# A change to a kernel

A Trainium2 kernel in Tile. Each change is traced through the code before it is run; then its result is given, and at the end why.

## The inputs

From the reference program:

~~~python
D_MODEL = 1024
BATCH = 1
SEQ = 1024
DEPTH = 1
DEC_BATCH = 1
DEC_SEQ = 512
PAST_LEN = 128
MIX_WIDTH = D_MODEL
MLA_HEADS = 8
QK_NOPE = 64
QK_ROPE = 32
V_HEAD = 64
MLA_WIDTH = MLA_HEADS * V_HEAD
Q_LORA = 256
KV_LORA = 256
FNET_GROUPS = 4
FNET_WIDTH = MIX_WIDTH - MLA_WIDTH
FNET_GROUP_DIM = FNET_WIDTH // FNET_GROUPS
IN_COLS = Q_LORA + KV_LORA + QK_ROPE + FNET_WIDTH
D_FF = 2816
CONV_W = 3
ROPE_THETA = 10000.0
RMS_EPS = 1e-6
Q_BLOCK = 128
ATTN_SCALE = 1.0 / math.sqrt(QK_NOPE + QK_ROPE)
kernel_name = "hybrid_mla_fnet_convffn_encoder"
_drawn_inputs = setup_inputs
def setup_inputs(seed: int = 0) -> dict:
    key = jax.random.key(seed)
    ks = jax.random.split(key, 20)
    f32 = jnp.float32
    def nrm(k, shape, fan_in):
        return jax.random.normal(k, shape, f32) * (fan_in ** -0.5)
    def gain(k, dim):
        return 1.0 + 0.02 * jax.random.normal(k, (DEPTH, dim), f32)
    return {
        "x_prompt": jax.random.normal(ks[0], (BATCH, SEQ, D_MODEL), f32),
        "x_sample": jax.random.normal(ks[1], (DEC_BATCH, DEC_SEQ, D_MODEL), f32),
        "g_pre_mix": gain(ks[2], D_MODEL),
        "w_in": nrm(ks[3], (DEPTH, D_MODEL, IN_COLS), D_MODEL),
        "g_q": gain(ks[4], Q_LORA),
        "w_uq": nrm(ks[5], (DEPTH, Q_LORA, MLA_HEADS * (QK_NOPE + QK_ROPE)), Q_LORA),
        "g_kv": gain(ks[6], KV_LORA),
        "w_ukv": nrm(ks[7], (DEPTH, KV_LORA, MLA_HEADS * (QK_NOPE + V_HEAD)), KV_LORA),
        "w_fnet": nrm(ks[8], (DEPTH, FNET_GROUPS, FNET_GROUP_DIM, FNET_GROUP_DIM), FNET_GROUP_DIM),
        "w_out": nrm(ks[9], (DEPTH, MIX_WIDTH, D_MODEL), MIX_WIDTH),
        "g_post_mix": gain(ks[10], D_MODEL),
        "g_pre_ffn": gain(ks[11], D_MODEL),
        "w_gate": nrm(ks[12], (DEPTH, D_MODEL, D_FF), D_MODEL),
        "w_up": nrm(ks[13], (DEPTH, D_MODEL, D_FF), D_MODEL),
        "conv_w": nrm(ks[14], (DEPTH, CONV_W, D_FF), CONV_W),
        "conv_b": 0.01 * jax.random.normal(ks[15], (DEPTH, D_FF), f32),
        "w_down": nrm(ks[16], (DEPTH, D_FF, D_MODEL), D_FF),
        "g_post_ffn": gain(ks[17], D_MODEL),
    }
def setup_inputs(seed=0):
    import zlib
    import numpy as np
    out = dict(_drawn_inputs(seed))
    spreads = {}
    factors = {'g_pre_mix': 3.33,
     'g_q': 8.0,
     'g_kv': 8.0,
     'g_post_mix': 3.536,
     'g_pre_ffn': 3.388,
     'conv_b': 22.834,
     'g_post_ffn': 17.762}
    for name, (base, spread) in spreads.items():
        noise = np.random.default_rng([zlib.crc32(name.encode()), seed]).standard_normal(out[name].shape)
        drawn = base * np.exp(spread * noise) if base else spread * noise
        out[name] = __import__('jax').numpy.asarray(drawn.astype(out[name].dtype))
    for name, factor in factors.items():
        out[name] = (out[name] * factor).astype(out[name].dtype)
    return out
~~~

## The kernel

This version passes the check below. Parts that the changes do not touch are left out, as marked.

~~~python
import math
from contextlib import ExitStack
import concourse.bass as bass
import concourse.tile as tile
from concourse import mybir
from concourse.masks import make_identity
from concourse._compat import with_exitstack
F32 = mybir.dt.float32
F32R = mybir.dt.float32r
AF = mybir.ActivationFunctionType
ALU = mybir.AluOpType
AX = mybir.AxisListType
PSUM = bass.MemoryType.PSUM
DRAM = bass.MemoryType.DRAM
P = 128
D = 1024
KT = D // P
S_LONG = 1024
S_SHORT = 512
HEADS = 8
NOPE = 64
ROPE = 32
LORA = 256
GROUPS = 4
D_FF = 2816
NJ = D_FF // P
EPS = 1e-6
ORDER = (7, 0, 1, 2, 3, 4, 5, 6)
ATTN_SCALE = 1.0 / math.sqrt(NOPE + ROPE)
NPG = 51
# ... lines 31 to 42 left out
):
    nc = tc.nc
    w_in, w_uq, w_ukv, w_fnet, w_out = w_in[0], w_uq[0], w_ukv[0], w_fnet[0], w_out[0]
    w_gate, w_up, conv_w, w_down = w_gate[0], w_up[0], conv_w[0], w_down[0]
    sb = ctx.enter_context(tc.tile_pool(name="sb", bufs=1))
    psp = ctx.enter_context(tc.tile_pool(name="psp", bufs=1, space=PSUM))
    dr = ctx.enter_context(tc.tile_pool(name="dr", bufs=1, space=DRAM))
    uid = [0]
    def nm(base):
        uid[0] += 1
        return f"{base}_{uid[0]}"
    def pg(shape, dt, base):
        return sb.tile(shape, dt, tag="pg", bufs=NPG, name=nm(base))
    def small(base, n=1, bufs=8):
        return sb.tile([P, n], F32, tag=f"sm_{base}", bufs=bufs, name=nm(base))
    def ps1(base):
        return psp.tile([P, 512], F32, tag="ps", bufs=4, name=nm(base))
    def ps2(base):
        return psp.tile([P, 1024], F32, tag="ps2", bufs=2, name=nm(base))
    def f32(ap):
        return ap.bitcast(F32)
    mm = nc.tensor.matmul
    def load(dst, src):
        nc.sync.dma_start(dst, src)
    def store(dst, src):
        nc.sync.dma_start(dst, src)
    pending = [[], []]
    def store_later(dst, src):
        pending[1].append((dst, src))
    def flush(keep=0):
        pending[0] += pending[1][:0 if keep else len(pending[1])]
        for dst, src in pending[0]:
            store(dst, src)
        pending[:] = [pending[1] if keep else [], []]
    def split(hi, lo, src, lo_eng=None):
        nc.scalar.copy(hi, src)
        (lo_eng or nc.gpsimd).tensor_tensor(out=lo, in0=src, in1=f32(hi), op=ALU.subtract)
    ident = sb.tile([P, P], F32, name="ident")
    make_identity(nc, ident)
    sel = sb.tile([P, P], F32, name="sel")
    mhalf = sb.tile([P, 2], F32, name="mhalf")
    nc.vector.memset(mhalf, -0.5)
    mone = sb.tile([P, 1], F32, name="mone")
    nc.vector.memset(mone, -1.0)
    par = sb.tile([P, P], F32, name="par")
    first_row = {}
    def load_params(col, entries):
        rows = pg([P, P], F32, "parr")
        row = 0
        for keys, ap, n in entries:
            load(rows[row:row + n, :], ap.rearrange("(k p) -> k p", p=P))
            step = n // len(keys)
            for i, key in enumerate(keys):
                first_row[key] = col + row + i * step
            row += n
        return col, row, rows
    def finish_params(col, row, rows):
        pt0 = ps1("pt0")
        nc.tensor.transpose(pt0[:, 0:row], rows[0:row, :], ident[0:row, 0:row])
        nc.vector.tensor_copy(par[:, col:col + row], pt0[:, 0:row])
    def param(key, i):
        c = first_row[key] + i
        return par[:, c:c + 1]
    def rstd(ss, n, cols=1):
        v = small("v", cols)
        nc.vector.tensor_scalar(out=v, in0=ss, scalar1=1.0 / n, scalar2=EPS, op0=ALU.mult, op1=ALU.add)
        r = small("r", cols)
        nc.gpsimd.tensor_tensor(out=r, in0=v, in1=mhalf[:, 0:cols], op=ALU.pow)
        return r
    def transposed_split(blocks, col, gcol, base):
        pt = ps1(base)
        for b in range(4):
            nc.tensor.transpose(pt[:, b * P:(b + 1) * P], blocks[b][:, col:col + P], ident)
        t = pg([P, 2, 512], F32R, base)
        nc.scalar.activation(t[:, 0, :], pt, AF.Copy, scale=gcol)
        nc.vector.scalar_tensor_tensor(out=t[:, 1, :], in0=pt, scalar=gcol, in1=f32(t[:, 0, :]), op0=ALU.mult, op1=ALU.subtract)
        return t
    def seq(x, y, S, tdft, name):
        q = Ctx()
        q.x, q.y, q.S, q.tdft, q.name = x[0], y[0], S, tdft, name
        q.C = S // 512
        q.KB = S // P
        q.mixT = dr.tile([D, S], F32, name=f"mixT_{name}")
        q.x1 = dr.tile([S, D], F32, name=f"x1_{name}")
# ... lines 127 to 132 left out
    def load_x(q, c, blocks=range(4)):
        xs = []
        for b in blocks:
            t0 = c * 512 + b * P
            xb = pg([P, D], F32, "xb")
            load(xb, q.x[t0:t0 + P, :])
            xs.append(xb)
        return xs
    def norm_x(xs):
        for xb in xs:
            junk = pg([P, D], F32, "junk")
            ss = small("ss")
            nc.scalar.activation(junk, xb, AF.Square, accum_out=ss)
            r = rstd(ss, D)
            nc.vector.tensor_scalar(out=xb, in0=xb, scalar1=r, scalar2=None, op0=ALU.mult)
    def prep_win(w, k, raw, eng):
        hi = pg([P, 1024], F32R, "winh")
        lo = pg([P, 1024], F32R, "winl")
        split(hi, lo, raw, eng)
        w.t.append((hi, lo))
    def load_win(k):
        raw = pg([P, 1024], F32, "winr")
        load(raw[:, 0:512], w_in[k * P:(k + 1) * P, 0:512])
        load(raw[:, 512:1024], w_in[k * P:(k + 1) * P, 544:1056])
        return raw
    def prep_win_kr(w):
        krr = pg([P, KT, 32], F32, "krr")
        load(krr, w_in[:, 512:544].rearrange("(k p) c -> p k c", p=P))
        w.kr = pg([P, KT, P], F32R, "krw")
        nc.scalar.copy(w.kr[:, :, 0:32], krr)
        nc.gpsimd.tensor_tensor(out=w.kr[:, :, 64:96], in0=krr, in1=f32(w.kr[:, :, 0:32]), op=ALU.subtract)
        for o in (0, 64):
            nc.gpsimd.tensor_copy(w.kr[:, :, o + 32:o + 48], f32(w.kr[:, :, o + 16:o + 32]))
            nc.gpsimd.tensor_copy(w.kr[:, :, o + 48:o + 64], f32(w.kr[:, :, o:o + 16]))
    def transpose_blocks(xs, k, bs, t):
        pt = ps1("hT")
        n = len(bs) * P
        for i, b in enumerate(bs):
            nc.tensor.transpose(pt[:, i * P:(i + 1) * P], xs[b][:, k * P:(k + 1) * P], ident)
        s, g = slice(bs[0] * P, bs[0] * P + n), param("pre", k)
        nc.scalar.activation(t[:, 0, s], pt[:, 0:n], AF.Copy, scale=g)
        nc.vector.scalar_tensor_tensor(out=t[:, 1, s], in0=pt[:, 0:n], scalar=g, in1=f32(t[:, 0, s]), op0=ALU.mult, op1=ALU.subtract)
    def transpose_x1(xs, k):
        return transposed_split(xs, k * P, param("pre", k), "hT")
    def in_products(w, hT, bs, outs, ks=range(KT)):
        for k in ks:
            wh, wl = w.t[k]
            for b, o in zip(bs, outs):
                s = slice(b * P, (b + 1) * P)
                for part, ww in ((0, wh), (0, wl), (1, wh)):
                    for i in range(2):
                        mm(o[i], hT[k][:, part, s], ww[:, i * 512:(i + 1) * 512],
                           start=(k == 0 and part == 0 and ww is wh), stop=(k == KT - 1 and part == 1))
    def pair_out(wide):
        if wide:
            t = ps2("pc")
            return t[:, 0:512], t[:, 512:1024]
        return ps1("pc"), ps1("pf")
    def in_finish(q, c, b, o, cb):
# ... lines 192 to 196 left out
        for i in range(2):
            hs = slice(i * LORA, (i + 1) * LORA)
            nc.scalar.activation(cn[:, hs], pc[:, hs], AF.Square, accum_out=ss[:, i:i + 1])
        r = rstd(ss, LORA, 2)
        for i in range(2):
            hs = slice(i * LORA, (i + 1) * LORA)
            nc.vector.tensor_scalar(out=cn[:, hs], in0=pc[:, hs], scalar1=r[:, i:i + 1], scalar2=None, op0=ALU.mult)
        cb.append(cn)
        tb = c * 4 + b
        half = q.KB // 2
# ... lines 207 to 219 left out
    def key_rope(q, c, w, hT, cs4):
        pk = ps1("pk")
        for k in range(KT):
            mm(pk, w.kr[:, k, :], hT[k][:, 0, :], start=(k == 0), stop=False)
            mm(pk, w.kr[:, k, :], hT[k][:, 1, :], start=False, stop=(k == KT - 1))
        km = pg([P, 512], F32, "km")
        nc.vector.tensor_tensor(out=km, in0=pk, in1=cs4[:, c * 512:(c + 1) * 512], op=ALU.mult)
        return km
    def key_rope_finish(q, c, km):
        if q.kr is None:
            q.kr = pg([P, q.S], F32, "kr")
        pk2 = ps1("pk2")
        mm(pk2, sel, km, start=True, stop=True)
        nc.scalar.copy(q.kr[:, c * 512:(c + 1) * 512], pk2)
    def transpose_c(q, c, cb):
        for t in range(4):
            q.c[t][c] = transposed_split(cb, t * P, param("q", t) if t < 2 else param("kv", t - 2), "cT")
    def prep_fourier():
        w = Ctx()
        tb = pg([P, 2, P], F32, "dft")
        load(tb, t_dft.rearrange("t p c -> p t c"))
        wf = pg([P, GROUPS, P], F32, "wf")
        load(wf, w_fnet.rearrange("g p c -> p g c"))
        raw = pg([P, 2, GROUPS * P], F32, "abr")
        for i in range(2):
            pa = ps1("pa")
            mm(pa, tb[:, i, :], wf.rearrange("p g c -> p (g c)"), start=True, stop=True)
            nc.scalar.copy(raw[:, i, :], pa)
        w.hi = pg([P, 2, GROUPS * P], F32R, "abh")
        w.lo = pg([P, 2, GROUPS * P], F32R, "abl")
        split(w.hi, w.lo, raw)
        return w
    def fourier_load(q, n):
        raw = pg([P, 2, q.tdft.shape[3]], F32, "tr")
        load(raw, q.tdft[n])
        q.traw[n] = raw
    def fourier_table(q, n, eng=None):
        w = q.tdft.shape[3]
        if 4 * w <= 1024:
            t = pg([P, 2, 2, w], F32R, "th")
            th, tl = t[:, 0], t[:, 1]
        else:
            th = pg([P, 2, w], F32R, "th")
            tl = pg([P, 2, w], F32R, "tl")
        split(th, tl, q.traw[n], eng)
        q.tab[n] = (th, tl)
    def fourier_operand(q, key):
        eh = pg([P, 2, 512], F32R, "eh")
        el = pg([P, 2, 512], F32R, "el")
        split(eh, el, q.fold[key], nc.vector)
        q.ops[key] = (eh, el)
    def fourier_fold(q):
        a, b = q.fold["s", 0], q.fold["s", 1]
        for key, op in (("e", ALU.add), ("o", ALU.subtract)):
            t = q.fold[key] = pg([P, 2, 512], F32, "ff")
            nc.gpsimd.tensor_tensor(out=t, in0=a, in1=b, op=op)
    def fourier_positions(q, g):
        H, Q = q.S // 2, q.S // 4
        gs = slice(g * P, (g + 1) * P)
        yh = pg([P, 2, 2, Q], F32R, "yh")
        yl = pg([P, 2, 2, Q], F32R, "yl")
        py = [ps1("py"), ps1("py")]
        def products(i, cols, terms, first, last):
            o = py[i][:, cols]
            for z, (key, j, n, m, tc) in enumerate(terms):
                (eh, el), (th, tl) = q.ops[key], q.tab[n]
                a = first and z == 0
                mm(o, eh[:, j, gs], th[:, m, tc], start=a, stop=False)
                mm(o, eh[:, j, gs], tl[:, m, tc], start=False, stop=False)
                mm(o, el[:, j, gs], th[:, m, tc], start=False, stop=(last and z == len(terms) - 1))
        full = slice(0, H)
        if q.C == 1:
            for i, key in enumerate("sd"):
                products(i, full, [((key, 0), n, n, i, full) for n in range(2)], True, True)
        else:
            products(1, full, [(("d", 0), n, 0, n, full) for n in range(2)], True, False)
            for c, key in enumerate("eo"):
                cs = slice(c * Q, (c + 1) * Q)
                products(0, cs, [(key, n, 2, n, cs) for n in range(2)], True, True)
            products(1, full, [(("d", 1), n, 1, n, full) for n in range(2)], False, True)
        for i in range(2):
            src, dh, dl = py[i][:, full], yh[:, :, i, :], yl[:, :, i, :]
            if q.C == 2 and i == 0:
                src = src.rearrange("p (c t j) -> p c t j", c=2, t=2)
                dh, dl = (t.rearrange("p t (j c) -> p c t j", c=2) for t in (dh, dl))
            else:
                src = src.rearrange("p (t j) -> p t j", t=2)
            nc.scalar.copy(dh, src)
            nc.vector.tensor_tensor(out=dl, in0=src, in1=f32(dh), op=ALU.subtract)
        return yh, yl
    def fourier_channels(q, g, w, y):
        S, H, Q = q.S, q.S // 2, q.S // 4
        norm = 1.0 / math.sqrt(S * P)
        gs = slice(g * P, (g + 1) * P)
        yh, yl = y
        yh2, yl2 = (t.rearrange("p t i j -> p t (i j)") for t in y)
        def product(o, i, yhi, ylo):
            mm(o, w.hi[:, i, gs], yhi, start=True, stop=False)
            mm(o, w.hi[:, i, gs], ylo, start=False, stop=False)
            mm(o, w.lo[:, i, gs], yhi, start=False, stop=True)
        pv = ps1("pv")
        product(pv[:, 0:H], 1, yh2[:, 1, :], yl2[:, 1, :])
        pu = ps1("pu")
        product(pu[:, 0:H], 0, yh2[:, 0, :], yl2[:, 0, :])
        px = ps1("px")
        product(px[:, 0:2], 0, yh2[:, 1, 0:2], yl2[:, 1, 0:2])
        vs = pg([P, H], F32, "vs")
        nc.scalar.mul(vs, pv[:, 0:H], norm)
        nc.vector.memset(vs[:, 0:1], 0.0)
        fT = pg([P, S], F32, "fT")
        def stt(o, a, b, op):
            nc.vector.scalar_tensor_tensor(out=o, in0=a, scalar=norm, in1=b, op0=ALU.mult, op1=op)
        stt(fT[:, 0:H:2], pu[:, 0:Q], vs[:, 0:Q], ALU.subtract)
        stt(fT[:, 1:H:2], pu[:, Q:H], vs[:, Q:H], ALU.subtract)
        stt(fT[:, S - 2:H:-2], pu[:, 1:Q], vs[:, 1:Q], ALU.add)
        stt(fT[:, S - 1:H:-2], pu[:, Q:H], vs[:, Q:H], ALU.add)
        nc.scalar.mul(fT[:, H:H + 1], px[:, 0:1], norm)
        store(q.mixT[512 + g * P:512 + (g + 1) * P, :], fT)
    def fourier_steps(q, w):
        y = [None] * GROUPS
        def positions(g):
            y[g] = fourier_positions(q, g)
        def channels(g):
            fourier_channels(q, g, w, y[g])
        steps = [lambda: positions(0)]
        for g in range(GROUPS):
            if g + 1 < GROUPS:
                steps.append(lambda g=g: positions(g + 1))
            steps.append(lambda g=g: channels(g))
        return steps
    def load_attention(ws, w, cols):
        for kt in range(2):
            raw = pg([P, HEADS, cols], F32, "wqkvr")
            load(raw, w[kt * P:(kt + 1) * P, :].rearrange("p (h c) -> p h c", h=HEADS))
            ws.append(raw)
    def prep_attention_kv(w, wkv):
        w.q, w.k, w.v = [], [], []
        for kt in range(2):
            raw = wkv[kt]
            t = pg([P, 2, HEADS, 64], F32R, "wv")
            split(t[:, 0], t[:, 1], raw[:, :, 64:128], nc.vector)
            w.v.append(t.rearrange("p t h c -> p t (h c)"))
            t = pg([P, 2, HEADS, 64], F32R, "wk")
            for d0, s0, n in ((0, ORDER[0], 1), (1, 0, HEADS - 1)):
                split(t[:, 0, d0:d0 + n], t[:, 1, d0:d0 + n], raw[:, s0:s0 + n, 0:64])
            w.k.append(t.rearrange("p t h c -> p t (h c)"))
    def prep_attention_q(w, wq):
        for kt in range(2):
            raw = wq[kt]
            arr = pg([P, HEADS, P], F32, "wqa")
            for odd in range(2):
                src = raw[:, odd::2, :]
                dst = arr[:, odd::2, :]
                n0, r0 = (0, 64) if odd else (64, 0)
                nc.vector.tensor_copy(dst[:, :, n0:n0 + 64], src[:, :, 0:64])
                nc.vector.tensor_copy(dst[:, :, r0:r0 + 32], src[:, :, 64:96])
                nc.vector.tensor_copy(dst[:, :, r0 + 32:r0 + 48], src[:, :, 80:96])
                nc.vector.tensor_copy(dst[:, :, r0 + 48:r0 + 64], src[:, :, 64:80])
            hi = pg([P, HEADS, P], F32R, "wqh")
            lo = pg([P, HEADS, P], F32R, "wql")
            split(hi, lo, arr)
            w.q.append((hi, lo))
        w.cs = []
        for i in range(2):
            t = pg([P, S_LONG], F32, "cs")
            load(t, t_rope[i])
            w.cs.append(t)
    def attention_values(q, w, blocks=None):
        for b in blocks or range(q.KB):
            c, s = b // 4, slice((b % 4) * P, (b % 4 + 1) * P)
            pv = ps1("pv")
            for kt in range(2):
                ct = q.c[2 + kt][c]
                mm(pv, ct[:, 0, s], w.v[kt][:, 0, :], start=(kt == 0), stop=False)
                mm(pv, ct[:, 0, s], w.v[kt][:, 1, :], start=False, stop=False)
                mm(pv, ct[:, 1, s], w.v[kt][:, 0, :], start=False, stop=(kt == 1))
            t = pg([P, 4, 4, 64], F32R, "vc")
            src = pv.rearrange("p (a b c) -> p a b c", a=4, b=2)
            nc.scalar.copy(t[:, :, 0:4:3, :], src)
            nc.vector.tensor_tensor(out=t[:, :, 1:3, :], in0=src, in1=f32(t[:, :, 0:4:3, :]), op=ALU.subtract)
            q.vc[b] = t.rearrange("p a b c -> p a (b c)")
    def attention_keys(q):
        S, C = q.S, q.C
        for odd in range(2):
            rows = slice(64, P) if odd else slice(0, 64)
            if C == 1:
                t = pg([P, 2, S], F32R, "kt")
                hi, lo = t[:, 0, :], t[:, 1, :]
            else:
                hi, lo = pg([P, S], F32R, "kt"), pg([P, S], F32R, "kt")
            nc.scalar.copy(hi[rows, :], q.kr[rows, :])
            nc.vector.tensor_tensor(out=lo[rows, :], in0=q.kr[rows, :], in1=f32(hi[rows, :]), op=ALU.subtract)
            q.ks.append((hi, lo))
    def project_k(q, w, i):
        for c in range(q.C):
            pk = ps1("pk")
            s0 = i * P
            for kt in range(2):
                ct = q.c[2 + kt][c]
                mm(pk, w.k[kt][:, 0, s0:s0 + P], ct[:, 0, :], start=(kt == 0), stop=False)
                mm(pk, w.k[kt][:, 0, s0:s0 + P], ct[:, 1, :], start=False, stop=False)
                mm(pk, w.k[kt][:, 1, s0:s0 + P], ct[:, 0, :], start=False, stop=(kt == 1))
            cc = slice(c * 512, (c + 1) * 512)
            for odd in (1, 0):
                rows = slice(0, 64) if odd else slice(64, P)
                hi, lo = q.ks[odd]
                nc.scalar.copy(hi[rows, cc], pk[rows, :])
                nc.vector.tensor_tensor(out=lo[rows, cc], in0=pk[rows, :], in1=f32(hi[rows, cc]), op=ALU.subtract)
    def project_q(q, w, h):
        S = q.S
        if q.C == 1:
            t = pg([P, 2, S], F32R, "qh")
            hi, lo = t[:, 0, :], t[:, 1, :]
        else:
            hi, lo = pg([P, S], F32R, "qh"), pg([P, S], F32R, "ql")
        for c in range(q.C):
            pq = ps1("pq")
            for kt in range(2):
                ct = q.c[kt][c]
                wh, wl = w.q[kt]
                mm(pq, wh[:, h, :], ct[:, 0, :], start=(kt == 0), stop=False)
                mm(pq, wh[:, h, :], ct[:, 1, :], start=False, stop=False)
                mm(pq, wl[:, h, :], ct[:, 0, :], start=False, stop=(kt == 1))
            cc = slice(c * 512, (c + 1) * 512)
            t = pg([P, 512], F32, "qt")
            nc.vector.tensor_tensor(out=t, in0=pq, in1=w.cs[h % 2][:, cc], op=ALU.mult)
            split(hi[:, cc], lo[:, cc], t, nc.vector if q.C == 1 else None)
        q.qt[h] = (hi, lo)
    def scores(q, h, c, b, pr):
        S = q.S
        qh, ql = q.qt[h]
        kh, kl = q.ks[h % 2]
        s = slice(c * 512 + b * P, c * 512 + (b + 1) * P)
        sc = ps2("sc")
        halves = [slice(i * 512, (i + 1) * 512) for i in range(q.C)]
        for st, mv, a, z in ((qh, kh, True, False), (qh, kl, False, False), (ql, kh, False, True)):
            for hs in halves:
                mm(sc[:, hs], st[:, s], mv[:, hs], start=a, stop=z)
        mx = small("mx")
        sm = small("sm")
        nc.vector.tensor_reduce(out=mx, in_=sc[:, 0:S], op=ALU.max, axis=AX.X, negate=True)
        nc.scalar.activation(pr, sc[:, 0:S], AF.Exp, bias=mx, scale=1.0, accum_out=sm)
        rs = small("rs")
        nc.gpsimd.tensor_tensor(out=rs, in0=sm, in1=mone, op=ALU.pow)
        nc.gpsimd.tensor_tensor(out=pr, in0=pr, in1=rs.to_broadcast([P, S]), op=ALU.mult)
    def transpose_p(q, prs, kb):
        pt = ps1("pt")
        for b in range(4):
            nc.tensor.transpose(pt[:, b * P:(b + 1) * P], prs[b][:, kb * P:(kb + 1) * P], ident)
        t = pg([P, 2, 512], F32R, "pT")
        nc.scalar.copy(t[:, 0, :], pt)
        nc.vector.tensor_tensor(out=t[:, 1, :], in0=pt, in1=f32(t[:, 0, :]), op=ALU.subtract)
        return t
    def values(q, h, kb, t, pa):
        st = q.vc[kb][:, h // 2, (h % 2) * P:(h % 2 + 1) * P]
        mm(pa, st, t[:, 0, :], start=(kb == 0), stop=False)
        mm(pa, st, t[:, 1, :], start=False, stop=(kb == q.KB - 1))
    def attention_finish(q, h, c, pa):
        rows, other = (slice(64, P), slice(0, 64)) if h % 2 else (slice(0, 64), slice(64, P))
        t = pg([P, 512], F32, "at")
        nc.scalar.copy(t[rows, :], pa[other, :])
        nc.vector.tensor_tensor(out=t[rows, :], in0=pa[rows, :], in1=t[rows, :], op=ALU.add)
        store(q.mixT[h * 64:(h + 1) * 64, c * 512:(c + 1) * 512], t[rows, :])
    def attention(seqs, w, late, hooks):
        units = [(q, h, c) for q in seqs for h in ORDER for c in range(q.C)]
        LAG = 4
        queue = []
        prev = None
        def weigh():
            q, h, c, kb, t, pa = queue.pop(0)
            values(q, h, kb, t, pa)
            if kb == q.KB - 1:
                attention_finish(q, h, c, pa)
        for i in range(len(units) + 1):
# ... lines 494 to 501 left out
            for b in range(4):
                if cur is not None:
# ... lines 504 to 512 left out
                    scores(q, h, c, b, pr)
                    prs.append(pr)
                    if after is not None and after[2] == 0:
                        if b == 0:
                            project_q(after[0], w, after[1])
                        if b == 3 and after[1] % 2 == 1 and after[1] != ORDER[0]:
                            project_k(after[0], w, (after[1] + 1) // 2)
                        if b == 3 and after[1] == ORDER[0]:
                            attention_keys(after[0])
                            project_k(after[0], w, 0)
                if prev is not None:
                    q, h, c, ps = prev
                    per = q.KB // 4
                    for kb in range(b * per, (b + 1) * per):
                        t = transpose_p(q, ps, kb)
                        if pa is None:
                            pa = ps1("pa")
                        queue.append((q, h, c, kb, t, pa))
                        if len(queue) > LAG:
                            weigh()
                if cur is None and b == 0:
                    rest()
            prev = (*cur, prs) if cur is not None else None
        while queue:
            weigh()
    def load_wout(k):
        raw = pg([P, D], F32, "wor")
        load(raw, w_out[k * P:(k + 1) * P, :])
        return raw
    def prep_wout(raw, eng=None):
        hi = pg([P, D], F32R, "woh")
        lo = pg([P, D], F32R, "wol")
        split(hi, lo, raw, eng)
        return hi, lo
    def broadcast_gain(g):
        t = pg([P, D], F32, "gb")
        load(t, g.to_broadcast([P, D]))
        return t
    def mix_load(q, c):
        raws = []
        for k in range(0, KT, 2):
            raw = pg([P, 2, 512], F32, "mtr")
            load(raw, q.mixT[k * P:(k + 2) * P, c * 512:(c + 1) * 512].rearrange("(k p) s -> p k s", p=P))
            raws.append(raw)
        return raws
    def mix_operands(raws):
        mt = []
        for k, raw in enumerate(raws):
            hi = pg([P, 2, 512], F32R, "mth")
            lo = pg([P, 2, 512], F32R, "mtl")
            split(hi, lo, raw, nc.vector if k % 2 else nc.gpsimd)
            mt += [(hi[:, 0], lo[:, 0]), (hi[:, 1], lo[:, 1])]
        return mt
    HALVES = (slice(0, 512), slice(512, 1024))
    def out_product(b, mt, w):
        s = slice(b * P, (b + 1) * P)
        pm = ps2("pm")
        for k in range(KT):
            ah, al = mt[k]
            wh, wl = w[k]
            for st, mv in ((ah, wh), (ah, wl), (al, wh)):
                for hs in HALVES:
                    mm(pm[:, hs], st[:, s], mv[:, hs], start=(k == 0 and st is ah and mv is wh), stop=(k == KT - 1 and st is al))
        return pm
    def out_finish(q, c, b, pm, gb):
        t0 = c * 512 + b * P
        xb = pg([P, D], F32, "xb")
        load(xb, q.x[t0:t0 + P, :])
        m = pg([P, D], F32, "m")
        ss = small("ss")
        nc.scalar.activation(m, pm, AF.Square, accum_out=ss)
        r = rstd(ss, D)
        nc.vector.scalar_tensor_tensor(out=m, in0=pm, scalar=r, in1=gb, op0=ALU.mult, op1=ALU.mult)
        nc.vector.tensor_tensor(out=xb, in0=xb, in1=m, op=ALU.add)
        store(q.x1[t0:t0 + P, :], xb)
        ss = small("ss")
        nc.scalar.activation(m, xb, AF.Square, accum_out=ss)
        r = rstd(ss, D)
        nc.vector.tensor_scalar(out=m, in0=xb, scalar1=r, scalar2=None, op0=ALU.mult)
        return m
    def out_block(q, c, b, mt, w, gb):
        return out_finish(q, c, b, out_product(b, mt, w), gb)
    def transpose_h2(q, c, hb):
        for k in range(KT):
            q.h2[k][c] = transposed_split(hb, k * P, param("ffn", k), "h2T")
    def tt(eng, o, a, b, op):
        eng.tensor_tensor(out=o, in0=a, in1=b, op=op)
    def combine_left(a11, a12, a21, a22, base, eng):
        s12, s34 = pg([P, 2, 512], F32, base), pg([P, 2, 512], F32, base)
        n = a11.shape[1]
        s = [t[:, i, 0:n] for t in (s12, s34) for i in range(2)]
        tt(eng, s[0], a21, a22, ALU.add)
        tt(eng, s[1], s[0], a11, ALU.subtract)
        tt(eng, s[2], a11, a21, ALU.subtract)
        tt(eng, s[3], a12, s[1], ALU.subtract)
        return s12, s34
    def combine_right(b11, b12, b21, b22, base, eng, eng2=None):
        t12, t34 = pg([P, 2, 512], F32, base), pg([P, 2, 512], F32, base)
        tt(eng, t12[:, 0, :], b12, b11, ALU.subtract)
        tt(eng, t12[:, 1, :], b22, t12[:, 0, :], ALU.subtract)
        tt(eng2 or eng, t34[:, 0, :], b22, b12, ALU.subtract)
        tt(eng2 or eng, t34[:, 1, :], b21, t12[:, 1, :], ALU.subtract)
        return t12, t34
    def operand(src, base, eng):
        t = pg([P, 2, 512], F32R, base)
        split(t[:, 0, :], t[:, 1, :], src, eng)
        return t
    NPAIR = NJ // 2
    A11, A12, A22, S1, S2, S3, S4 = range(7)
    left = [dr.tile([7, P, 768], F32, name=f"left_{p}") for p in range(NPAIR)]
    def load_weight(w, j):
        raw = pg([P, KT, P], F32, "wr")
        load(raw, w[:, j * P:(j + 1) * P].rearrange("(k p) c -> p k c", p=P))
        return raw
    def convolve(g, t, j, S):
        nc.scalar.activation(t, g, AF.Identity, scale=param("w1", j), bias=param("cb", j))
        nc.vector.scalar_tensor_tensor(out=t[:, 1:S], in0=g[:, 0:S - 1], scalar=param("w0", j), in1=t[:, 1:S], op0=ALU.mult, op1=ALU.add)
        nc.vector.scalar_tensor_tensor(out=t[:, 0:S - 1], in0=g[:, 1:S], scalar=param("w2", j), in1=t[:, 0:S - 1], op0=ALU.mult, op1=ALU.add)
        nc.scalar.activation(t, t, AF.Gelu_apprx_tanh)
    class ShortGateUp:
        AHEAD = 3
        def __init__(self, q):
            self.q = q
            self.order = [(kind, j) for j in range(NJ) for kind in "gu"]
            self.done = 0
            self.ready = {}
            self.pair = None
        def prepare(self, upto):
            while self.done < min(upto, len(self.order)):
                kind, j = key = self.order[self.done]
                raw = load_weight(w_gate if kind == "g" else w_up, j)
                hi = pg([P, KT, P], F32R, "wh")
                lo = pg([P, KT, P], F32R, "wl")
                split(hi, lo, raw, nc.vector if kind == "u" else nc.gpsimd)
                self.ready[key] = (hi, lo)
                self.done += 1
        def product(self, kind, j, o):
            self.prepare(self.order.index((kind, j)) + 1 + self.AHEAD)
            hi, lo = self.ready.pop((kind, j))
            for k in range(KT):
                for st, part in ((hi, 0), (hi, 1), (lo, 0)):
                    mm(o, st[:, k, :], self.q.h2[k][0][:, part, :], start=(k == 0 and st is hi and part == 0), stop=(k == KT - 1 and st is lo))
            return o
        def unit(self, j):
            S = self.q.S
# ... lines 658 to 673 left out
    class LongGateUp:
        def __init__(self, q):
            self.q = q
            self.a = [[None] * 4 for _ in range(7)]
            self.raw, self.w = {}, {}
            self.t = None
# ... lines 680 to 696 left out
        def left_operands(self, kk, n):
            for i, src in self.parts[n]:
                self.a[i][kk] = operand(src, "hl", nc.vector if i % 2 else nc.gpsimd)
        def fetch(self, j):
            if j < NJ and j not in self.raw:
                self.raw[j] = load_weight(w_gate, j), load_weight(w_up, j)
# ... lines 703 to 710 left out
            def step(n):
                if n == "b11":
                    box["t"] = combine_right(b11, b12, b21, b22, "wt", nc.gpsimd)
                t12, t34 = box["t"]
                src = dict(b11=b11, t2=t12[:, 1, :], b21=b21, t1=t12[:, 0, :], t3=t34[:, 0, :], t4=t34[:, 1, :], b22=b22)[n]
                w[n] = operand(src, "wx", nc.vector if n in ("t1", "b22") else nc.gpsimd)
            return [lambda n=n: step(n) for n in ("b11", "t2", "b21", "t1", "t3", "t4", "b22")]
        def product(self, o, i, w, start, stop):
            for kk in range(4):
                a, s = self.a[i][kk], slice(kk * P, (kk + 1) * P)
                for wp, ap in ((0, 0), (0, 1), (1, 0)):
                    mm(o, w[:, wp, s], a[:, ap, :], start=(start and kk == 0 and wp == 0 and ap == 0), stop=(stop and kk == 3 and wp == 1), skip_group_check=True)
        def unit(self, j, down=None):
            S = self.q.S
# ... lines 725 to 770 left out
            p, t1, t2 = j // 2, self.t, t
            s = combine_left(t1[:, 0:512], t2[:, 0:512], t1[:, 512:S], t2[:, 512:S], "sa", nc.vector)
            if down is not None:
                down.raw["aw", 0, p] = s[0][:, 0:1, :]
# ... lines 775 to 780 left out
    class Down:
        AHEAD = 9
        BLOCKS = (4, 5, 0, 1, 2, 3)
        ORDER = (
            (S1, "t1", True), (S2, "t2", True), (A22, "t4", True), (A11, (0, 0), True), (A12, (1, 0), False), (S3, "t3", True), (S4, (1, 1), True),
        )
        def __init__(self, short, long):
            self.rows = [(long, b * P, 512 + b * P) for b in range(4)] + [(short, b * P, 256 + b * P) for b in range(2)]
            self.keys = [(n, p) for n in range(7) for p in range(NPAIR)]
            self.done = self.fetched = 0
            self.raw, self.ready, self.comb = {}, {}, {}
        def fetch(self, upto):
            while self.fetched < min(upto, len(self.keys)):
                n, p = key = self.keys[self.fetched]
                i, what, _ = self.ORDER[n]
                if p % 2 == 0 and ("aw", n, p) not in self.raw:
                    self.raw["aw", n, p] = self.left(i, range(p, min(p + 2, NPAIR)), slice(0, 512), "raw")
                if p % 4 == 0:
                    self.raw["an", n, p] = self.left(i, range(p, min(p + 4, NPAIR)), slice(512, 768), "ran")
                rows = w_down[2 * p * P:(2 * p + 2) * P, :].rearrange("(i p) c -> p i c", p=P)
                if what == "t1":
                    t = pg([P, 2, 512], F32, "rb")
                    load(t, rows[:, 0, :].rearrange("p (h c) -> p h c", h=2))
                elif what == "t3":
                    t = pg([P, 2, 512], F32, "rb")
                    load(t, rows[:, :, 512:1024])
                else:
                    j, h = what if not isinstance(what, str) else (1, 1 if what == "t2" else 0)
                    t = pg([P, 512], F32, "rb")
                    load(t, rows[:, j, h * 512:(h + 1) * 512])
                self.raw["b", n, p] = t
                self.fetched += 1
        def left(self, i, ps, cols, base):
            ra = pg([P, len(ps), cols.stop - cols.start], F32, base)
            for z, p in enumerate(ps):
                load(ra[:, z, :], left[p][i, :, cols])
            return ra
        def both(self, ra, base):
            hi, lo = (pg(list(ra.shape), F32R, base) for _ in range(2))
            split(hi, lo, ra, nc.vector)
            return hi, lo
        def right(self, n, p, what):
# ... lines 823 to 825 left out
            if what == "t3":
                tt(nc.vector, rb[:, 1, :], rb[:, 1, :], rb[:, 0, :], ALU.subtract)
                return rb[:, 1, :]
            if what == "t1" and p % 2 == 0:
                self.comb[p // 2] = pg([P, 2, 512], F32, "tc")
            t = self.comb[p // 2][:, p % 2, :]
# ... lines 832 to 836 left out
        def prepare(self, upto):
            self.fetch(upto)
            while self.done < min(upto, len(self.keys)):
                n, p = self.keys[self.done]
                if p % 2 == 0:
                    self.wide = self.both(self.raw.pop(("aw", n, p)), "aw")
                if p % 4 == 0:
                    self.narrow = self.both(self.raw.pop(("an", n, p)), "an")
                w = operand(self.right(n, p, self.ORDER[n][1]), "bw", nc.gpsimd)
                self.ready[n, p] = ([t[:, p % 2, :] for t in self.wide], [t[:, p % 4, :] for t in self.narrow], w)
                self.done += 1
        def products(self, o, b, ops, start, stop):
            wide, narrow, w = ops
            (ah, al), s = (wide, b) if b < 4 else (narrow, b - 4)
            s = slice(s * P, (s + 1) * P)
            for st, wp in ((ah, 0), (ah, 1), (al, 0)):
                mm(o, st[:, s], w[:, wp, :], start=(start and st is ah and wp == 0), stop=(stop and st is al), skip_group_check=True)
        def banks(self):
            wide = ps2("po2")
            return [ps1("po") for _ in range(4)] + [wide[:, 0:512], wide[:, 512:1024]]
        def halves(self, base):
            t = [pg([P, 2, 512], F32, base) for _ in range(3)]
            return [t[b // 2][:, b % 2, :] for b in range(6)]
        def run(self):
# ... lines 861 to 863 left out
            for n in range(last):
                if self.ORDER[n][2]:
                    bk = self.banks()
                for p in range(NPAIR):
# ... lines 868 to 871 left out
                    for b in range(6):
                        self.products(bk[b], b, ops, self.ORDER[n][2] and p == 0, p == NPAIR - 1)
                    flush()
                    if n == 5 and p % 2 == 0:
                        self.start_first(c11[p // 2], ss[p // 2])
                if n == 0:
# ... lines 878 to 909 left out
            for i, b in enumerate(blocks):
                nxt = self.residual(blocks[i + 1], 1) if i < 5 else None
                for p in range(NPAIR):
                    self.products(bk[b], b, self.ready[last, p], p == 0, p == NPAIR - 1)
                    if i < 3 and p in (2, 7):
                        k = blocks[2 * i + p // 7]
                        self.finish_second(k, c2[k])
                self.finish_first(b, bk[b], m5[b], c11[b], ss[b], xb)
                xb = nxt
        def residual(self, b, i):
            q, t0 = self.rows[b][0], self.rows[b][i]
            xb = pg([P, D], F32, "x1")
            load(xb, q.x1[t0:t0 + P, :])
            return xb
        def finish_second(self, b, c):
            q, _, t0 = self.rows[b]
            c = c.rearrange("p i c -> p (i c)")
            xb = self.residual(b, 2)
            ss = small("ss")
            nc.scalar.activation(self.junk, c, AF.Square, accum_out=ss)
            tt(nc.gpsimd, c, c, self.gb, ALU.mult)
            r = rstd(ss, D)
            nc.vector.scalar_tensor_tensor(out=xb, in0=c, scalar=r, in1=xb, op0=ALU.mult, op1=ALU.add)
            store(q.y[t0:t0 + P, :], xb)
        def start_first(self, c, ss):
            nc.scalar.activation(self.junk[:, 0:512], c, AF.Square, accum_out=ss[:, 0:1])
            tt(nc.gpsimd, c, c, self.gb[:, 0:512], ALU.mult)
        def finish_first(self, b, po, u, c11, ss, xb):
            q, t0, _ = self.rows[b]
            c = pg([P, 512], F32, "c12")
            tt(nc.vector, c, po, u, ALU.add)
            nc.scalar.activation(self.junk[:, 0:512], c, AF.Square, accum_out=ss[:, 1:2])
            sa = small("ss")
            tt(nc.vector, sa, ss[:, 0:1], ss[:, 1:2], ALU.add)
            tt(nc.vector if b in self.BLOCKS[-2:] else nc.gpsimd, c, c, self.gb[:, 512:1024], ALU.mult)
            r = rstd(sa, D)
            for h, hs in ((c11, HALVES[0]), (c, HALVES[1])):
                nc.vector.scalar_tensor_tensor(out=xb[:, hs], in0=h, scalar=r, in1=xb[:, hs], op0=ALU.mult, op1=ALU.add)
                store(q.y[t0:t0 + P, hs], xb[:, hs])
    short = seq(x_sample, y_sample, S_SHORT, t_dft_s, "s")
    long = seq(x_prompt, y_prompt, S_LONG, t_dft_l, "l")
    chunks = [(short, 0), (long, 0), (long, 1)]
    win = Ctx()
    win.t = []
    xs, raws = [], []
    for b in range(4):
        xs += load_x(*chunks[0], (b,))
        if b == 0:
            pre = load_params(0, [(("pre",), g_pre_mix[0], KT)])
        raws.append(load_win(b))
    raws += [load_win(k) for k in range(4, KT)]
    hT = [pg([P, 2, 512], F32R, "hT") for _ in range(KT)]
    first = [pair_out(True), pair_out(True)]
    norm_x(xs[0:1])
    finish_params(*pre)
    prep_win(win, 0, raws[0], nc.vector)
    transpose_blocks(xs, 0, (0,), hT[0])
    norm_x(xs[1:2])
    in_products(win, hT, (0,), first[0:1], (0,))
    prep_win(win, 1, raws[1], nc.vector)
    transpose_blocks(xs, 1, (0,), hT[1])
    in_products(win, hT, (0,), first[0:1], (1,))
    prep_win(win, 2, raws[2], nc.gpsimd)
    for k in range(2):
        transpose_blocks(xs, k, (1,), hT[k])
        in_products(win, hT, (1,), first[1:2], (k,))
    for k in range(2, KT):
        transpose_blocks(xs, k, (0, 1), hT[k])
        if k + 1 < KT:
            prep_win(win, k + 1, raws[k + 1], nc.gpsimd if k % 2 else nc.vector)
        in_products(win, hT, (0, 1), first, (k,))
        if k in (2, 3):
            norm_x(xs[k:k + 1])
        if k >= 4:
            for i in (2 * k - 8, 2 * k - 7):
                transpose_blocks(xs, i, (2, 3), hT[i])
    prep_win_kr(win)
    load(sel, t_sel)
    rest = load_params(KT, [
        (("ffn",), g_pre_ffn[0], KT), (("q",), g_q[0], 2), (("kv",), g_kv[0], 2),
        (("w0", "w1", "w2"), conv_w.rearrange("i f -> (i f)"), 3 * NJ), (("cb",), conv_b[0], NJ),
    ])
    cs4 = pg([P, S_LONG], F32, "cs4")
    load(cs4, t_rope[2])
    prev = None
    fs = []
    def between0():
        wf.append(prep_fourier())
        for n in range(2):
            fourier_load(short, n)
            fourier_table(short, n, nc.vector if n % 2 else nc.gpsimd)
        for key in "sd":
            fourier_operand(short, (key, 0))
        fs.extend(fourier_steps(short, wf[0]))
    def between1():
        load_attention(wkvr, w_ukv, NOPE + 64)
        for f in fs[:3]:
            f()
    def between2():
        for f in fs[3:7]:
            f()
        for n in (0, 2):
            fourier_load(long, n)
    def between3():
        prep_attention_kv(wa, wkvr)
        fourier_fold(long)
        fs[7]()
    wf, wkvr, wqr = [], [], []
    wa = Ctx()
    between = [between0, between1, between2, between3]
    for i, (q, c) in enumerate(chunks):
        if i + 1 < len(chunks):
            xs = load_x(*chunks[i + 1])
        cb = Blocks()
        blocks = [0, 1, 2, 3]
        if i == 0:
            for b, o in enumerate(first):
                in_finish(q, c, b, o, cb)
            blocks = [2, 3]
        for b in blocks:
            o = pair_out(not (i == 0 and b == 2))
            in_products(win, hT, (b,), (o,))
            if b == 3 and i + 1 < len(chunks):
                nxt = [transpose_x1(xs, k) for k in range(2)]
            in_finish(q, c, b, o, cb)
            if b == 0 and i == 1:
                finish_params(*rest)
            if b == 0 and prev is not None:
                key_rope_finish(prev[0], prev[1], prev[3])
                transpose_c(*prev[:3])
            if b == 2 and i + 1 < len(chunks):
                norm_x(xs)
            if i == 2:
                between[b]()
        cur = hT
        if i + 1 < len(chunks):
            hT = nxt + [transpose_x1(xs, k) for k in range(2, KT)]
        else:
            transpose_c(q, c, cb)
        km = key_rope(q, c, win, cur, cs4)
        prev = (q, c, cb, km)
    fourier_load(long, 1)
    load_attention(wqr, w_uq, NOPE + ROPE)
    fourier_table(long, 0)
    fourier_operand(long, ("d", 0))
    fourier_table(long, 2)
    for key in "eo":
        fourier_operand(long, key)
    attention_values(short, wa)
    key_rope_finish(prev[0], prev[1], prev[3])
    fourier_table(long, 1)
    fourier_operand(long, ("d", 1))
    for i, f in enumerate(fourier_steps(long, wf[0])):
        f()
        if i == 1:
            prep_attention_q(wa, wqr)
            attention_keys(short)
    project_k(short, wa, 0)
    project_q(short, wa, ORDER[0])
    gb1 = broadcast_gain(g_post_mix)
    wo = []
    hooks = {}
    def at(unit, f):
        hooks.setdefault(unit, []).append(f)
    box = {}
    raws = {}
    def wload(k):
        raws[k] = load_wout(k)
    def wsplit(k):
        wo.append(prep_wout(raws[k], nc.vector if k % 2 else nc.gpsimd))
    for k, load_at, split_at in (
        (0, (5, 0, 0), (5, 1, 2)), (1, (5, 1, 0), (6, 0, 2)), (2, (6, 1, 2), (7, 0, 0)), (3, (6, 1, 2), (7, 0, 1)),
        (4, (6, 1, 3), (7, 0, 2)), (5, (7, 0, 0), (7, 0, 3)), (6, (7, 0, 1), (7, 1, 0)), (7, (7, 0, 2), (7, 1, 1)),
    ):
        at(("l", *load_at), lambda k=k: wload(k))
        at(("l", *split_at), lambda k=k: wsplit(k))
    for b in range(8):
        at(("s", b // 2, 0, b % 2 * 2), lambda b=b: attention_values(long, wa, (b,)))
    at(("l", 7, 1, 0), lambda: box.update(mr=mix_load(short, 0), mt=[]))
    at(("l", 7, 1, 3), lambda: box["mt"].extend(mix_operands(box["mr"][0:2])))
    gu_short, gu_long = ShortGateUp(short), LongGateUp(long)
    def mix_short():
        mt = box["mt"]
        mt += mix_operands(box["mr"][2:4])
        hb = box["hb"] = []
        for b in range(3):
            hb.append(out_block(short, 0, b, mt, wo, gb1))
            if b == 1:
                gu_short.prepare(2)
        return lambda: hb.append(out_block(short, 0, 3, mt, wo, gb1))
    attention((short, long), wa, mix_short, hooks)
    short.h2 = [[None] for _ in range(KT)]
    transpose_h2(short, 0, box["hb"])
    hb = ([], [])
    steps = {}
    steps[1] = [lambda: box.update(mr=mix_load(long, 0))]
    steps[2] = [lambda: box.update(mt=mix_operands(box["mr"]))]
    def blocks(c, bs):
        for b in bs:
            hb[c].append(out_block(long, c, b, box["mt"], wo, gb1))
    def last_block():
        raws = mix_load(long, 1)
        pm = out_product(3, box["mt"], wo)
        box["mt"] = mix_operands(raws)
        hb[0].append(out_finish(long, 0, 3, pm, gb1))
    steps[3] = [lambda: blocks(0, range(2))]
    steps[4] = [lambda: blocks(0, (2,)), last_block]
    steps[5] = [lambda: blocks(1, range(2))]
    steps[6] = [lambda: blocks(1, range(2, 4))]
    for kk in range(4):
        steps[8 + 3 * kk] = [lambda kk=kk: gu_long.left(kk, hb)]
        steps[9 + 3 * kk] = [lambda kk=kk: gu_long.left_operands(kk, slice(0, 4))]
        steps[10 + 3 * kk] = [lambda kk=kk: gu_long.left_operands(kk, slice(4, 7))]
    steps.setdefault(NJ - 2, []).append(lambda: gu_long.fetch(0))
    steps.setdefault(NJ - 1, []).extend([lambda: [f() for f in gu_long.weight_steps(0)], lambda: gu_long.fetch(1)])
    for j in range(NJ):
        for f in steps.get(j, ()):
            f()
        gu_short.unit(j)
    down = Down(short, long)
    for j in range(NJ):
        gu_long.unit(j, down if j == NJ - 1 else None)
    down.run()
def _tables():
    import numpy as np
    f4 = np.float32
    pos = np.arange(S_LONG, dtype=f4)
    inv = (f4(10000.0) ** (-np.arange(0, ROPE, 2, dtype=f4) / f4(ROPE))).astype(f4)
    ang = (pos[:, None] * inv[None, :]).astype(f4)
    cos, sin = np.cos(ang).T.astype(f4), np.sin(ang).T.astype(f4)
    one = np.ones((64, S_LONG), f4)
# ... lines 1141 to 1151 left out
    for S in (S_LONG, S_SHORT):
        H, Q = S // 2, S // 4
# ... lines 1154 to 1157 left out
        se[:, 0] = np.where(n % 2, -1.0, 1.0)
        odd = np.concatenate([np.cos(ao), np.sin(ao)], 1).reshape(H // P, P, H)
        if S == S_SHORT:
            even = np.concatenate([np.cos(ae), se], 1).reshape(H // P, P, H)
            t = np.stack([even, odd], 2)
        else:
            even = np.concatenate([np.cos(ae[:, 0::2]), se[:, 0::2], np.cos(ae[:, 1::2]), se[:, 1::2]], 1)[:Q].reshape(Q // P, P, H)
            t = np.concatenate([odd, even]).reshape(3, 2, P, H).transpose(0, 2, 1, 3)
        out.append(np.ascontiguousarray(t).astype(f4))
    return out
_INS = ['x_prompt', 'x_sample', 'g_pre_mix', 'w_in', 'g_q', 'w_uq', 'g_kv', 'w_ukv', 'w_fnet', 'w_out',
        'g_post_mix', 'g_pre_ffn', 'w_gate', 'w_up', 'conv_w', 'conv_b', 'w_down', 'g_post_ffn']
_TABLES = ['t_rope', 't_sel', 't_dft', 't_dft_l', 't_dft_s']
_OUTS = [((1, S_LONG, D), 'float32'), ((1, S_SHORT, D), 'float32')]
def kernel(**inputs):
# ... lines 1173 to 1180 left out
    for name, a in feeds:
        arrays[f"in_{name}_dram"] = a
        args.append(nc.dram_tensor(f"in_{name}_dram", a.shape, _mybir.dt.from_np(a.dtype), kind="ExternalInput").ap())
    for i, (shape, dtype) in enumerate(_OUTS):
        dt = _mybir.dt.from_np(_np.dtype(dtype))
        args.append(nc.dram_tensor(f"out_{i}_dram", shape, dt, kind="ExternalOutput").ap())
# ... lines 1187 to 1191 left out
~~~

## The check

Each version is built for the chip and then run in the instruction-level simulator with its race detector on. The run must end, and the outputs must be finite and agree with the reference within bounds. A version can fail by a data race, a semaphore race, a deadlock, NaN or inf, wrong values, a read of memory that it has not written, or a refusal by the build. The simulator fills memory that was never written with NaN and refuses most reads of bytes that still belong to an earlier tile. Tile gives a tile its slot at its first write; tiles of one tag take their slots in the order in which the code first writes them, while other ready work may be reordered; a deadlock over slots is found when the kernel is built.

## Change 1, to the kernel above

~~~diff
--- before.py
+++ after.py
@@ -454,7 +454,12 @@
         halves = [slice(i * 512, (i + 1) * 512) for i in range(q.C)]
         for st, mv, a, z in ((qh, kh, True, False), (qh, kl, False, False), (ql, kh, False, True)):
             for hs in halves:
-                mm(sc[:, hs], st[:, s], mv[:, hs], start=a, stop=z)
+                if z:
+                    for g in range(2):
+                        rr = slice(32 * g + (64 if hs.start else 0), 32 * g + 32 + (64 if hs.start else 0))
+                        mm(sc[:, hs], st[rr, s], mv[rr, hs], start=a, stop=z)
+                else:
+                    mm(sc[:, hs], st[:, s], mv[:, hs], start=a, stop=z)
         mx = small("mx")
         sm = small("sm")
         nc.vector.tensor_reduce(out=mx, in_=sc[:, 0:S], op=ALU.max, axis=AX.X, negate=True)
@@ -1002,20 +1007,18 @@
             fourier_operand(short, (key, 0))
         fs.extend(fourier_steps(short, wf[0]))
     def between1():
-        load_attention(wkvr, w_ukv, NOPE + 64)
         for f in fs[:3]:
             f()
     def between2():
         for f in fs[3:7]:
             f()
+        load_attention(wkvr, w_ukv, NOPE + 64)
         for n in (0, 2):
             fourier_load(long, n)
     def between3():
-        prep_attention_kv(wa, wkvr)
         fourier_fold(long)
         fs[7]()
     wf, wkvr, wqr = [], [], []
-    wa = Ctx()
     between = [between0, between1, between2, between3]
     for i, (q, c) in enumerate(chunks):
         if i + 1 < len(chunks):
@@ -1050,6 +1053,8 @@
         prev = (q, c, cb, km)
     fourier_load(long, 1)
     load_attention(wqr, w_uq, NOPE + ROPE)
+    wa = Ctx()
+    prep_attention_kv(wa, wkvr)
     fourier_table(long, 0)
     fourier_operand(long, ("d", 0))
     fourier_table(long, 2)
~~~

### Trace

1. Hunks, in order.
 - `scores`: the `z` term (`ql` against `kh`) becomes two matmuls per half over 32-row slices `rr` of `st` and `mv`, all into `sc[:, hs]` (tag "ps2", 2 slots, two banks each).
 - `between1`/`between2`: `load_attention(wkvr, ...)` moves one hook later; two "pg" tiles "wkvqr".
 - `between3`: `prep_attention_kv` leaves.
 - `wa = Ctx()` and `prep_attention_kv(wa, wkvr)` move after `load_attention(wqr, ...)`; tiles "wv" and "wk", two of each, in tag "pg".

2. Slices of the `z` term. `hs.start` is 0 for the first half: g=0 gives `rr` = 0:32, g=1 gives 32:64. For `hs.start` = 512, g=0 gives 64:96 and g=1 gives 96:128. Start partitions 0, 32, 64, 96 are the legal row positions, and `st[rr, s]` and `mv[rr, hs]` start at the same partition. `st[rr, s]` is 32 x 128 and `mv[rr, hs]` is 32 x 512, so the output is 128 x 512: one full 2 KiB bank per half. Shapes and operand alignment close.

3. Are all 128 contraction rows still covered? Both earlier terms use `st[:, s]`, 128 rows. The new term covers rows 0:64 only for columns 0:512, and rows 64:128 only for columns 512:1024. For `short` (C=1) `halves` holds one slice, so rows 64:128 of `ql` by `kh` never enter any score. For an even head, `project_k` puts the no-position part in rows 64:128 (`rows = slice(0, 64) if odd else slice(64, P)`), so this drops a real correction. The result is finite but less exact. The loss is a low-part product; with `g_q` and `g_kv` scaled by 8 the logits are large, so it may matter, but the bounds are not printed. This stands as a possible value fault.

4. Flags. The `z` matmuls have start=False and stop=True, twice per bank. The Trainium skill's PSUM page says `last_mm` has no observable effect on hardware and that a matmul without `first_mm` adds where the bit is set; the first term's start=True set those bits. The second add therefore reaches the sum arithmetically. Whether the group check objects to a matmul after stop is not shown, so nothing rests on it.

5. Can the two `z` matmuls of one half run at once? First trip, `hs` = 0:512: the first lies in row tile 0 (rows 0:32) and the second in row tile 32 (rows 32:64). They are neighbours on TensorE, with no instruction of another engine between them. Both write the same `sc[:, 0:512]`, all 128 partitions, so the same bank in all four quadrants, 512 fp32 columns. The TensorE page says that matmuls in distinct row groups run concurrently, starting about 4 ns apart. Their program-order completion does not keep the writes of two 500-column streams apart in time.

6. Does anything order those writes? Tile gives two TensorE instructions queue order only. The skill's PSUM page states that different row tiles cannot access one PSUM bank at the same time, that software must synchronise them, and that two TensorE writes from different row tiles of one tiling mode into one bank x quadrant raise `PSUM_COLLISION` at 4 or more columns. Here the count is 512. No wait separates g=0 from g=1, and both target one tile. The suspicion holds: a bank conflict, met on the first `scores` call (short, head 7, b=0) and on each later one. For the long sequence, the second half repeats it with rows 64:96 and 96:128 in the other bank. Between halves the banks differ, so that pair is harmless.

7. The moved preparation. Is `wa` named before its first read? Printed reads are `attention_values(short, wa)`, `prep_attention_q(wa, wqr)` and later, all after the new `wa = Ctx()`. `prep_attention_kv` fills `w.q, w.k, w.v` and `prep_attention_q` appends to `w.q` afterwards. The list is reset before it is appended to, so this closes.

8. Slots of "pg". Previously four "wv"/"wk" tiles lived from `between3`; now the two raw tiles live instead, so pressure there falls. At the new place, live tiles are about 12 `cT`, `km`, two `kr`, four folds, two `abh`/`abl`, three `tr`, two `wqkvr` for `wq`, two for `wkv` and four new: about 32 of 51. The `win` tiles' last readers are products already written above, so their release needs nothing later. No slot cycle appears. A `wkvqr` tile is 8 x 128 x 4 = 4096 bytes, as before, and is loaded in `between2` before its read.

9. Ranking. The moved loads and preparation close. The unordered row-tile writes into one bank exist in every `scores` call and are reached in execution before outputs are compared; the lost half of the `ql` correction comes second and depends on the bounds. The forecast is a PSUM bank conflict between the `g` = 0 and `g` = 1 matmuls.

Verdict before the run: it fails with a data race (chance of passing: 4 in 100).

### Result

The version failed with a data race.

~~~text
PsumBankConflict: PSUM bank conflict (core 0): PE WRITE(sc_389_1998) and the earlier PE WRITE(sc_389_1998) both use PSUM bank 2, partitions 0-31, and nothing orders them: the earlier instruction is PE instruction #1040 and engine PE is only synchronized with PE instructions through #1027. PSUM collision: two Tensor Engine matmuls from different row tiles (stationary operands at SBUF partitions 0 and 32, tiling mode 32x128) write the same PSUM bank quadrant (partitions 0-127 and 0-127) without ordering. The PE array runs different row tiles of one tiling mode concurrently; on trn2 this is NRT error 1004 (PSUM_COLLISION) at 4 or more fp32 columns per matmul and silently wrong sums at 1-2 columns.
Prior Instruction I-2001 :  PE Matmult wait:S[DVE_49]>=221 out=[dt.float32@sc_389_1998_set:[[1024, 128], [1, 512]]] in=[dt.float32r@kt_352_1807_set:[[1024, 32], [1, 512]], dt.float32r@qh_382_1973_set+512:[[1024, 32], [1, 128]]] start_tensor_calc=False stop_tensor_calc=True tile_size=(32, 128) tile_position=(0, 0) 
Current Instruction I-2002 :  PE Matmult out=[dt.float32@sc_389_1998_set:[[1024, 128], [1, 512]]] in=[dt.float32r@kt_352_1807_set+32768:[[1024, 32], [1, 512]], dt.float32r@qh_382_1973_set+33280:[[1024, 32], [1, 128]]] start_tensor_calc=False stop_tensor_calc=True tile_size=(32, 128) tile_position=(32, 0)  update:S[PE_49]+=8
~~~

## Why change 1 failed

Another version passed the same check. Against the failing version (the hunks that bear on the fault; 7 others are left out):

~~~diff
--- before.py
+++ after.py
@@ -454,12 +453,7 @@
         halves = [slice(i * 512, (i + 1) * 512) for i in range(q.C)]
         for st, mv, a, z in ((qh, kh, True, False), (qh, kl, False, False), (ql, kh, False, True)):
             for hs in halves:
-                if z:
-                    for g in range(2):
-                        rr = slice(32 * g + (64 if hs.start else 0), 32 * g + 32 + (64 if hs.start else 0))
-                        mm(sc[:, hs], st[rr, s], mv[rr, hs], start=a, stop=z)
-                else:
-                    mm(sc[:, hs], st[:, s], mv[:, hs], start=a, stop=z)
+                mm(sc[:, hs], st[:, s], mv[:, hs], start=a, stop=z)
         mx = small("mx")
         sm = small("sm")
         nc.vector.tensor_reduce(out=mx, in_=sc[:, 0:S], op=ALU.max, axis=AX.X, negate=True)
~~~

In `scores` the `z` branch cuts the contraction into 32-row slices. On the first call, with `hs.start` 0, g=0 gives rows 0:32 and g=1 gives rows 32:64. Both matmuls write the same 128 x 512 fp32 region `sc[:, hs]`.

The message shows this pair: I-2001 with `tile_position=(0, 0)` and I-2002 with `tile_position=(32, 0)`, both into `sc_389_1998`, bank 2. The stationary offsets +512 and +33280 are the low half of `qh_382` at rows 0 and 32. PE is synchronized with itself only through #1027, and the earlier instruction is #1040, so no wait separates them.

The deciding rule is in the Trainium skill's PSUM page and in the message: different row tiles of one tiling mode may not write the same PSUM bank quadrant at the same time, and software must order them. The TensorE page adds that matmuls in distinct row groups run concurrently, so issue order does not help.

The repair replaces the branch by `mm(sc[:, hs], st[:, s], mv[:, hs], start=a, stop=z)`. All 128 rows then form one row tile, which removes the pair: a cure, not a silencing.

A chip would be harmed: the PSUM page measured error 1004 at 4 or more columns, and here there are 512.

The trace in hindsight. Steps 5 and 6 decided it: two row tiles, one bank, queue order only. The first call named, short and head 7, follows from `ORDER` and `attention((short, long), ...)`, and the message's slice at offset 512 fits b=0.

Step 5's "two 500-column streams" is false: each is 512 columns. Steps 1 and 8 write "wkvqr"; the code has `"wqkvr"`.

The result does not settle step 4's doubt: the build accepted the repeated stop, but the run ended at I-2002, the matmul that follows the first stop. It also shows no build refusal over slots, as step 8 expected. Step 3's dropped rows are real in the code, but their effect on the outputs was not run; the passing version uses all 128 rows and lacks that fault. What steps 5 and 6 found in `scores` rests on printed lines; step 8's count of four folds does not wholly, since the `"d"` folds are made in lines not printed. Step 7 says that `prep_attention_kv` fills `w.q`; it only sets it to an empty list, and the order that the step found stands.

To carry over. When a matmul's contraction is cut into slices at different SBUF start partitions that accumulate into one PSUM region, check whether the slices are different row tiles writing the same bank with no wait between them. Then check that the slices together still cover every contraction row.
